# A change to a kernel

A Trainium2 kernel in Tile for eight cores. Each change is traced through the code before it is run; then its result is given, and at the end why.

## The inputs

From the reference program:

~~~python
D_MODEL = 2048
BATCH = 1
SEQ = 256
DEPTH = 1
CHUNK = 64
MEM_LEN = 256
FOX_HEADS = 8
FOX_HEAD_DIM = 128
FOX_WIDTH = FOX_HEADS * FOX_HEAD_DIM
LRU_WIDTH = 1024
LRU_BLOCKS = 8
LRU_BLOCK_DIM = LRU_WIDTH // LRU_BLOCKS
LRU_CONV = 4
LRU_C = 8.0
MEM_HEADS = 4
MEM_HEAD_DIM = 256
MEM_WIDTH = MEM_HEADS * MEM_HEAD_DIM
N_BRANCH = 3
BRANCH_WIDTH = 1024
FFN_HIDDEN = 5632
FFN_CONV = 3
Q_BLOCK = 128
EPS = 1e-6
IN_COLS = 3 * FOX_WIDTH + FOX_HEADS + 2 * LRU_WIDTH + MEM_WIDTH + N_BRANCH * D_MODEL
kernel_name = 'fox_rglru_mem_gated_hybrid'
~~~

The reference program's inputs, by name, type and shape, before any split over the cores:

~~~text
x: bfloat16 [1, 256, 2048]
mem: bfloat16 [1, 256, 2048]
g_mix: bfloat16 [1, 2048]
w_in: bfloat16 [1, 2048, 12296]
b_f: bfloat16 [1, 8]
g_q_fox: bfloat16 [1, 128]
g_k_fox: bfloat16 [1, 128]
w_lru_conv: bfloat16 [1, 4, 1024]
b_lru_conv: bfloat16 [1, 1024]
w_rg_a: bfloat16 [1, 8, 128, 128]
b_rg_a: bfloat16 [1, 8, 128]
w_rg_x: bfloat16 [1, 8, 128, 128]
b_rg_x: bfloat16 [1, 8, 128]
lru_lambda: bfloat16 [1, 1024]
g_mem: bfloat16 [1, 2048]
w_mem_kv: bfloat16 [1, 2048, 2048]
g_q_mem: bfloat16 [1, 256]
g_k_mem: bfloat16 [1, 256]
b_gate: bfloat16 [1, 3, 2048]
w_branch: bfloat16 [1, 3, 1024, 2048]
w_out: bfloat16 [1, 2048, 2048]
g_ffn: bfloat16 [1, 2048]
w_ffn_up: bfloat16 [1, 2048, 11264]
w_ffn_conv: bfloat16 [1, 3, 11264]
b_ffn_conv: bfloat16 [1, 11264]
w_ffn_down: bfloat16 [1, 5632, 2048]
~~~

## The kernel

This version passes the check below.

~~~python
import concourse.bass as bass
from concourse import mybir
from concourse.libnrt import logical_to_physical_core_id
BF = mybir.dt.bfloat16
F32 = mybir.dt.float32
ACT = mybir.ActivationFunctionType
OP = mybir.AluOpType
AX = mybir.AxisListType
EPS = 1e-6
ALL = ("core_a", "core_b", "hbm")
def input_shard_spec():
    return {
        "mem": (None, ALL, None),
        "w_lru_conv": (None, None, ALL),
        "b_lru_conv": (None, ALL),
        "w_rg_a": (None, ALL, None, None),
        "b_rg_a": (None, ALL, None),
        "w_rg_x": (None, ALL, None, None),
        "b_rg_x": (None, ALL, None),
        "lru_lambda": (None, ALL),
        "b_gate": (None, None, ALL),
        "w_branch": (None, None, None, ALL),
        "w_out": (None, None, ALL),
        "g_ffn": (None, ALL),
        "w_ffn_down": (None, None, ALL),
    }
def _phys(arm, r):
    base = arm.logical - arm.logical % 8
    return logical_to_physical_core_id(base + r, arm.node_id_4) % 8
def kernel(tc, ins, outs):
    nc = tc.nc
    out = outs[0]
    V, S, G = nc.vector, nc.scalar, nc.gpsimd
    NOSYNC = mybir.DependencyInfo(mybir.DependencyClass.NoSync, mybir.DependencyReason.DATA)
    class InOrder:
        prev = None
        def _put(self, i):
            if self.prev is not None:
                tc.add_manual_dep(i.ins, self.prev.ins.name, NOSYNC, reason="order")
            self.prev = i
            return i
        def matmul(self, *a, **k):
            return self._put(nc.tensor.matmul(*a, **k))
        def transpose(self, *a, **k):
            return self._put(nc.tensor.transpose(*a, **k))
    T = InOrder()
    pid = nc.sync.partition_id()
    w_in = ins["w_in"]
    from contextlib import ExitStack
    with ExitStack() as es:
        P = es.enter_context(tc.sbuf_pool(name="P", bufs=1))
        W = es.enter_context(tc.sbuf_pool(name="W", bufs=2))
        PS = es.enter_context(tc.psum_pool(name="PS", bufs=4))
        def mmt(name, w=512):
            return PS.tile([128, w], F32, name=name, tag="mm", bufs=4)
        def smt(name, w=512, dt=F32):
            return PS.tile([128, w], dt, name=name, tag="sm", bufs=2)
        def tpt(name, w=512):
            return PS.tile([128, w], BF, name=name, tag="tp", bufs=2)
        phases = {}
        SETS = ["natural_log_exp_and_others", "gelu_apprx_tanh_and_others"]
        def act(ph, *a, **k):
            if ph not in phases:
                ld = S.preload_act_table_set(SETS[(ph + 1) % 2])
                for i in phases.get(ph - 1, [None])[1:]:
                    tc.add_manual_dep(ld.ins, i.ins.name, NOSYNC, reason="table")
                phases[ph] = [ld]
            i = S.activation(*a, **k)
            tc.add_manual_dep(i.ins, phases[ph][0].ins.name, NOSYNC, reason="table")
            phases[ph].append(i)
            return i
        WF = P.tile([128, 8, 16], BF, name="WF")
        MEMT = P.tile([128, 8, 16, 32], BF, name="MEMT")
        QK = P.tile([128, 2, 256], F32, name="QK")
        VL = P.tile([128, 2, 256], F32, name="VL")
        LG = P.tile([128, 256], F32, name="LG")
        MQ = P.tile([128, 2, 128], F32, name="MQ")
        KV = P.tile([128, 2, 2, 256], F32, name="KV")
        EF = P.tile([128, 8, 256], BF, name="EF")
        EL = P.tile([128, 8, 256], BF, name="EL")
        EM = P.tile([128, 8, 2, 128], BF, name="EM")
        EMG = [P.tile([128, 8, 2, 128], BF, name=f"EMG{c}") for c in range(2)]
        EX = [P.tile([128, 8, 2, 128], BF, name=f"EX{c}") for c in range(2)]
        SSA = P.tile([8, 256], F32, name="SSA")
        shared = [WF, MEMT, QK, VL, LG, MQ, KV, EF, EL, EM, *EMG, *EX, SSA]
        mview = MEMT[:].rearrange("p r k t -> p (r k t)").rearrange("p (h r f) -> p h r f", h=2, r=8)
        EH = [mview[:, 0], mview[:, 1], EM[:].rearrange("p r d q -> p r (d q)"), *[e[:].rearrange("p r c q -> p r (c q)") for e in EMG]]
        EHM = EF[0:64]
        OUT = [e[:].rearrange("p r c q -> p r (c q)") for e in EX]
        ident = P.tile([128, 128], BF, name="ident")
        id32 = P.tile([128, 128], F32, name="id32")
        ones = P.tile([128, 128], BF, name="ones")
        ones32 = P.tile([128, 128], F32, name="ones32")
        tri = W.tile([128, 256], F32, name="tri", tag="t32", bufs=8)
        msk = P.tile([128, 128], F32, name="msk")
        b4 = P.tile([128, 128], F32, name="b4")
        cst = P.tile([128, 4], F32, name="cst")
        wz = W.tile([128, 512], BF, name="wz", tag="junk2", bufs=1)
        dummy = P.tile([128, 1], F32, name="dummy")
        s1 = P.tile([16, 128], BF, name="s1")
        s1m = P.tile([16, 128], BF, name="s1m")
        S.dma_start(out=s1[:], in_=ins["g_mix"][0].rearrange("(r p) -> r p", p=128))
        S.dma_start(out=s1m[:], in_=ins["g_mem"][0].rearrange("(r p) -> r p", p=128))
        V.memset(ident[:], 0.0)
        G.affine_select(out=ident[:], in_=ident[:], pattern=[[-1, 128]], compare_op=OP.not_equal, fill=1.0, base=0, channel_multiplier=1)
        V.memset(cst[:, 1:2], 1.0)
        eps_c, one_c, tiny_c = cst[:, 0:1], cst[:, 1:2], cst[:, 2:3]
        act(1, dummy[:], one_c, ACT.Ln)
        V.memset(ones[:], 1.0)
        V.memset(wz[:], 0.0)
        V.memset(cst[:, 0:1], EPS)
        V.memset(cst[:, 2:3], 1e-19)
        V.memset(cst[:, 3:4], 0.0)
        V.memset(ones32[:], 1.0)
        V.memset(b4[:], 1.0)
        V.memset(tri[:], 1.0)
        V.memset(msk[:], 0.0)
        V.tensor_copy(out=id32[:], in_=ident[:])
        memt = P.tile([128, 512], BF, name="memt")
        nc.gpsimd.dma_start(out=memt[:], in_=ins["mem"][0].rearrange("t (q d) -> (t q) d", q=4))
        G.affine_select(out=b4[:], in_=b4[:], pattern=[[-4, 32], [0, 4]], compare_op=OP.is_ge, fill=0.0, base=0, channel_multiplier=1)
        G.affine_select(out=b4[:], in_=b4[:], pattern=[[4, 32], [0, 4]], compare_op=OP.is_ge, fill=0.0, base=3, channel_multiplier=-1)
        G.affine_select(out=tri[:, 0:128], in_=tri[:, 0:128], pattern=[[1, 128]], compare_op=OP.is_ge, fill=0.0, base=0, channel_multiplier=-1)
        G.affine_select(out=msk[:], in_=msk[:], pattern=[[-1, 128]], compare_op=OP.is_ge, fill=-1e30, base=0, channel_multiplier=1)
        hist, bulk, small = [], [], []
        SYNC = mybir.DependencyInfo(mybir.DependencyClass.Sync, mybir.DependencyReason.DATA)
        gates = {}
        def wdma(dst, src, win=2, gate=None):
            bulk.append((dst, src, win, gate))
        def open_gate(name, op):
            tc.add_manual_dep(gates[name].ins, op.ins.name, SYNC, reason="let the exchange go first")
        def sdma(dst, src):
            small.append((dst, src))
        def flush(per):
            while bulk:
                dst, src, win, gate = bulk.pop(0)
                d = nc.sync.dma_start(out=dst, in_=src)
                if gate:
                    gates[gate] = d
                if len(hist) < 8:
                    win = 4
                if len(hist) >= win:
                    tc.add_manual_dep(d.ins, hist[-win].ins.name, SYNC, reason="pace")
                hist.append(d)
                for _ in range(per):
                    if small:
                        dst, src = small.pop(0)
                        nc.sync.dma_start(out=dst, in_=src)
        def wtile(name):
            return W.tile([128, 16, 256], BF, name=name, tag="w", bufs=6)
        def wload(name, src, pieces=2, gate=None, at=0):
            t = wtile(name)
            r = src.rearrange("(k p) f -> p k f", p=128)
            n = 16 // pieces
            for i in range(pieces):
                wdma(t[:, i * n:(i + 1) * n, :], r[:, i * n:(i + 1) * n, :], 4 if pieces == 4 else 2, gate if i == at else None)
            return t
        def col(w, off, n=256):
            return w[0, :, bass.ds(off, n)]
        xt = W.tile([128, 2, 2048], BF, name="xt", tag="w", bufs=6)
        xr_ = ins["x"][0].rearrange("(t p) f -> p t f", p=128)
        for i in range(4):
            nc.sync.dma_start(out=xt[:, :, i * 512:(i + 1) * 512], in_=xr_[:, :, i * 512:(i + 1) * 512])
        j256 = (pid // 2) * 256
        par = pid % 2
        wA = wload("wA", col(w_in, j256 + par * 1024), 4)
        wfl = P.tile([128, 16], BF, name="wfl")
        nc.gpsimd.dma_start(out=wfl[:].rearrange("p (k f) -> p k f", k=2),
                            in_=w_in[0, bass.ds(nc.gpsimd.partition_id() * 256, 256), 3072:3080].rearrange("(k p) f -> p k f", p=128))
        s2 = P.tile([128, 128], BF, name="s2")
        def row(r0, n, src):
            nc.gpsimd.dma_start(out=s2[r0:r0 + n, :], in_=src)
        row(16, 1, ins["g_q_fox"][:, :])
        row(17, 1, ins["g_k_fox"][:, :])
        row(15, 1, ins["lru_lambda"][:, :])
        row(8, 4, ins["w_lru_conv"][0])
        row(12, 1, ins["b_lru_conv"][:, :])
        row(13, 1, ins["b_rg_a"][0])
        row(14, 1, ins["b_rg_x"][0])
        row(0, 6, ins["b_gate"][0].rearrange("n (c p) -> (n c) p", p=128))
        row(6, 2, ins["g_ffn"][0].rearrange("(c p) -> c p", p=128))
        row(18, 2, ins["g_q_mem"][0].rearrange("(c p) -> c p", p=128))
        row(20, 2, ins["g_k_mem"][0].rearrange("(c p) -> c p", p=128))
        bft = P.tile([1, 8], BF, name="bft")
        nc.gpsimd.dma_start(out=bft[:], in_=ins["b_f"][:, :])
        wra = P.tile([128, 2, 128], BF, name="wra")
        nc.gpsimd.dma_start(out=wra[:, 0, :], in_=ins["w_rg_a"][0, 0])
        nc.gpsimd.dma_start(out=wra[:, 1, :], in_=ins["w_rg_x"][0, 0])
        s3 = P.tile([128, 128], BF, name="s3")
        cw, cb = ins["w_ffn_conv"], ins["b_ffn_conv"]
        for h in range(2):
            o = pid * 704 + h * 5632
            for v in range(4):
                src = (cw[0, v:v + 1, bass.ds(o, 704)] if v < 3 else cb[:, bass.ds(o, 704)])
                sdma(s3[h * 20 + v * 5:h * 20 + v * 5 + 5, :], src[0, 0:640].rearrange("(i p) -> i p", p=128))
                sdma(s3[40 + v:41 + v, h * 64:h * 64 + 64], src[:, 640:704])
        xown = P.tile([128, 2, 256], BF, name="xown")
        sdma(xown[:], ins["x"][0, :, bass.ds(pid * 256, 256)].rearrange("(t p) f -> p t f", p=128))
        wB = wload("wB", col(w_in, j256 + par * 1032 + 2048), 4)
        flush(0)
        wC = wload("wC", col(w_in, j256 + par * 1024 + 4104), 4)
        wKV = wload("wKV", col(ins["w_mem_kv"], j256 + par * 1024), 4, "kv", 2)
        flush(1)
        wG = [wload(f"wG{n}", col(w_in, pid * 256 + (6152 + n * 2048))) for n in range(3)]
        wbr0 = wtile("wbr0")
        wbr1 = P.tile([128, 8, 256], BF, name="wbr1")
        wbr = [wbr0[:, 0:8, :], wbr0[:, 8:16, :], wbr1[:]]
        rb = ins["w_branch"][0].rearrange("n (r p) f -> p (n r) f", p=128)
        for i in range(3):
            wdma(wbr[i], rb[:, i * 8:(i + 1) * 8, :])
        wo = wload("wo", ins["w_out"][0])
        wup = P.tile([128, 16, 2, 704], BF, name="wup")
        ru = ins["w_ffn_up"]
        for c0, c1 in ((0, 384), (384, 704)):
            for h in range(2):
                for k in range(4):
                    g = "up" if (c0, h, k) == (384, 0, 0) else None
                    wdma(wup[:, k * 4:(k + 1) * 4, h, c0:c1],
                         ru[0, k * 512:(k + 1) * 512, bass.ds(pid * 704 + h * 5632 + c0, c1 - c0)].rearrange("(k p) f -> p k f", p=128), 2 if c0 == 0 else 3, g)
        wd = []
        rd8 = ins["w_ffn_down"][0].rearrange("(r q) f -> r q f", r=8)
        for i in range(3):
            t = wtile(f"wd{i}")
            wd.append(t)
            for h in range(2):
                pc = 2 * i + h
                if pc < 5:
                    wdma(t[:, h * 8:(h + 1) * 8, :], rd8[:, pc * 128:(pc + 1) * 128, :].rearrange("r p f -> p r f"))
                else:
                    wdma(t[0:64, 8:16, :], rd8[:, 640:704, :].rearrange("r p f -> p r f"))
        flush(2)
        cc = es.enter_context(tc.collective(replica_groups=[list(range(8))], shared_outs=[t[:] for t in shared], sems=25))
        semi = iter(cc.sems)
        done = next(semi)
        sent = []
        def ag(dst, src, pat="R p f -> S p R f"):
            s = next(semi)
            inc = cc.remote_dma_broadcast_einops(dst[:], src, remote_sem=s, repeat=pat, local_sem=done)
            cc.wait_inc(s, inc, acquire=[dst[:]])
            sent.append((src, nc.gpsimd.remote_dma_broadcast_local_sem_inc))
        def p2p(plan, src_tile, acquire):
            s = next(semi)
            for arm in tc.SwitchCoreId([mybir.EngineType.Pool], n=128):
                rank, rid = arm.logical % 8, arm.pa.rid
                me, other = _phys(arm, rank), _phys(arm, rank ^ 1)
                tr, m = [], 0
                for (src, dst, to_me, ne) in plan(rank % 2):
                    mask = ((1 << ne) - 1) << m
                    m += ne
                    tr.append(bass.RemoteDMATransfer(dma_engine_mask=mask, srcs=[src], dsts=[
                        bass.Dst(dst, rid=rid, pnc=me if to_me else other, write_sem=s.sem)]))
                cc.remote_dma_fused(tr, local_sem=done)
            cc.wait_inc(s, 16, acquire=[t[:] for t in acquire], expected_ns=2000)
            sent.append((src_tile[:], 16))
        ag(WF, wfl[:])
        warm = smt("warm")
        for i in range(7):
            T.matmul(warm[:], lhsT=ones[:], rhs=wz[:], start=True, stop=True)
        g1p = tpt("g1p")
        T.transpose(g1p[:, 0:16], s1[:], ident[0:16, 0:16])
        g1 = P.tile([128, 16], F32, name="g1")
        V.tensor_copy(out=g1[:], in_=g1p[:, 0:16])
        hT = P.tile([128, 16, 256], BF, name="hT")
        ssx = P.tile([128, 2, 2], F32, name="ssx")
        for kt in range(16):
            tag = ("tp", "mm", "sm", "mm")[kt % 4]
            tp = PS.tile([128, 256], BF, name=f"xtp{kt}", tag=tag, bufs=4 if tag == "mm" else 2)
            for t in range(2):
                T.transpose(tp[:, t * 128:(t + 1) * 128], xt[:, t, kt * 128:(kt + 1) * 128], ident[:])
            if kt % 8 in (1, 4, 6):
                last_s = S.activation(hT[:, kt, :], tp[:], ACT.Copy, scale=g1[:, kt:kt + 1])
            else:
                last_v = V.tensor_scalar(hT[:, kt, :], tp[:], g1[:, kt:kt + 1], None, OP.mult)
        junk = W.tile([128, 1024], BF, name="junk", tag="t64", bufs=3)
        junkv = W.tile([128, 1024], BF, name="junkv", tag="t64", bufs=3)
        for i in range(2):
            q = S.activation(junk[:], xt[:, 0, i * 1024:(i + 1) * 1024], ACT.Square, accum_out=ssx[:, 0, i:i + 1])
            tc.add_manual_dep(q.ins, last_s.ins.name, NOSYNC, reason="order")
            last_s = q
            q = V.scalar_tensor_tensor(junkv[:], xt[:, 1, i * 1024:(i + 1) * 1024], 1.0, xt[:, 1, i * 1024:(i + 1) * 1024], OP.mult, OP.mult,
                                       accum_out=ssx[:, 1, i:i + 1])
            tc.add_manual_dep(q.ins, last_v.ins.name, NOSYNC, reason="order")
        ssx2 = P.tile([128, 2], F32, name="ssx2")
        V.tensor_reduce(ssx2[:], ssx[:], AX.X, OP.add)
        lnx = P.tile([128, 2], F32, name="lnx")
        rstdx = P.tile([128, 2], F32, name="rstdx")
        act(1, lnx[:], ssx2[:], ACT.Ln, bias=eps_c, scale=1.0 / 2048)
        rx = act(1, rstdx[:], lnx[:], ACT.Exp, scale=-0.5)
        dg = W.tile([128, 256], F32, name="dg", tag="t32", bufs=8)
        for t in range(2):
            V.tensor_scalar(dg[:, t * 128:(t + 1) * 128], id32[:], rstdx[:, t:t + 1], None, OP.mult)
        def block(name, w, rhs, hooks={}):
            ps = mmt(name)
            for u in range(32):
                if u in hooks:
                    hooks[u]()
                k, ct = u // 2, u % 2
                T.matmul(ps[:, ct * 256:(ct + 1) * 256], lhsT=w[:, k, ct * 128:(ct + 1) * 128], rhs=rhs(k),
                         start=(u == 0), stop=(u >= 30), skip_group_check=True)
            return ps
        def hk(k):
            return hT[:, k, :]
        def evac(name, ps, gate=None):
            o = W.tile([128, 2, 256], F32, name=name, tag="po", bufs=4)
            i = V.tensor_tensor(o[:], ps[:].rearrange("p (c t) -> p c t", c=2), rB2, OP.mult)
            if gate:
                open_gate(gate, i)
            return o
        def pair(o, dst):
            return lambda odd: [(o[:, odd, :], dst[:, odd, :], True, 8), (o[:, 1 - odd, :], dst[:, odd, :], False, 8)]
        pA = block("pA", wA, hk)
        rB = P.tile([128, 256], F32, name="rB")
        rB2 = rB[:].unsqueeze(1).to_broadcast([128, 2, 256])
        mloc = P.tile([128, 16, 32], BF, name="mloc")
        gm = P.tile([128, 16], F32, name="gm")
        gm4 = gm[:].rearrange("p (q j) -> p q j", q=4)
        ml4 = mloc[:].rearrange("p (q j) t -> p q j t", q=4)
        def norm_x():
            rbp = smt("rbp")
            T.matmul(rbp[:, 0:256], lhsT=ones32[:], rhs=dg[:], start=True, stop=True)
            V.tensor_copy(out=rB[:], in_=rbp[:, 0:256])
            oA = evac("oA", pA)
            p2p(pair(oA, QK), oA, [QK])
            msq = W.tile([128, 512], BF, name="msq", tag="junk2", bufs=1)
            mss = P.tile([128, 1], F32, name="mss")
            q = S.activation(msq[:], memt[:], ACT.Square, accum_out=mss[:])
            tc.add_manual_dep(q.ins, rx.ins.name, NOSYNC, reason="order")
            mbp = smt("mbp")
            T.matmul(mbp[:, 0:1], lhsT=b4[:], rhs=mss[:], start=True, stop=True)
            mln = P.tile([128, 1], F32, name="mln")
            act(1, mln[:], mbp[:, 0:1], ACT.Ln, bias=eps_c, scale=1.0 / 2048)
            act(1, mln[:], mln[:], ACT.Exp, scale=-0.5)
            V.tensor_scalar(memt[:], memt[:], mln[:], None, OP.mult)
        def mem_t():
            gmp = tpt("gmp")
            T.transpose(gmp[:, 0:16], s1m[:], ident[0:16, 0:16])
            V.tensor_copy(out=gm[:], in_=gmp[:, 0:16])
            tp = tpt("mtp")
            for jb in range(4):
                T.transpose(tp[:, jb * 128:(jb + 1) * 128], memt[:, jb * 128:(jb + 1) * 128], ident[:])
            for jb in range(4):
                V.tensor_tensor(ml4[:, :, jb, :], tp[:, jb * 128:(jb + 1) * 128].rearrange("p (t q) -> p q t", q=4),
                                gm4[:, :, jb:jb + 1].to_broadcast([128, 4, 32]), OP.mult)
            ag(MEMT, mloc[:], "R p k t -> S p R k t")
        pB = block("pB", wB, hk, {6: norm_x, 20: mem_t})
        oB = evac("oB", pB, "kv")
        p2p(pair(oB, VL), oB, [VL])
        bfp = smt("bfp")
        for t in range(2):
            for k in range(16):
                T.matmul(bfp[:, t * 8:t * 8 + 8], lhsT=hT[:, k, t * 128:(t + 1) * 128], rhs=WF[:, k // 2, (k % 2) * 8:(k % 2) * 8 + 8],
                         start=(k == 0), stop=(k == 15))
        T.matmul(bfp[:, 16:24], lhsT=ones[0:1, :], rhs=bft[:], start=True, stop=True)
        sq = W.tile([128, 2, 256], BF, name="sq", tag="junk2", bufs=1)
        sq_ = S.activation(sq[:], QK[:], ACT.Square)
        fz = P.tile([128, 6, 2, 8], F32, name="fz")
        bfb = P.tile([128, 8], F32, name="bfb")
        V.tensor_copy(out=bfb[:], in_=bfp[:, 16:24])
        V.tensor_tensor(fz[:, 0], bfp[:, 0:16].rearrange("p (t h) -> p t h", t=2), rstdx[:].unsqueeze(2).to_broadcast([128, 2, 8]), OP.mult)
        V.tensor_tensor(fz[:, 0], fz[:, 0], bfb[:].unsqueeze(1).to_broadcast([128, 2, 8]), OP.add)
        V.scalar_tensor_tensor(fz[:, 1], fz[:, 0], -1.0, fz[:, 0], OP.mult, OP.min)
        fe = act(1, fz[:, 2], fz[:, 1], ACT.Exp)
        tc.add_manual_dep(fe.ins, sq_.ins.name, NOSYNC, reason="order")
        act(1, fz[:, 3], fz[:, 2], ACT.Ln, bias=one_c)
        V.scalar_tensor_tensor(fz[:, 4], fz[:, 0], 0.0, fz[:, 3], OP.min, OP.subtract)
        lfB = W.tile([128, 2, 128], F32, name="lfB", tag="t32", bufs=8)
        V.tensor_copy(out=lfB[:], in_=fz[:, 4, :, bass.ds(V.partition_id(), 1)].to_broadcast([128, 2, 128]))
        cB0 = P.tile([128, 128], F32, name="cB0")
        cB1 = P.tile([128, 256], F32, name="cB1")
        def cumsum():
            cp = smt("cp")
            T.matmul(cp[:, 0:256], lhsT=lfB[:, 0, :], rhs=tri[:], start=True, stop=False)
            T.matmul(cp[:, 128:256], lhsT=lfB[:, 1, :], rhs=tri[:, 0:128], start=False, stop=True)
            V.tensor_tensor(cB0[:], cp[:, 0:128], msk[:], OP.subtract)
            V.tensor_copy(out=cB1[:, 0:128], in_=cp[:, 0:128])
            V.tensor_tensor(cB1[:, 128:256], cp[:, 128:256], msk[:], OP.subtract)
        g2p = tpt("g2p")
        T.transpose(g2p[:, 0:22], s2[0:22, :], ident[0:22, 0:22])
        g2 = P.tile([128, 22], F32, name="g2")
        V.tensor_copy(out=g2[:], in_=g2p[:, 0:22])
        hb = P.tile([128, 8], F32, name="hb")
        V.tensor_scalar(hb[:, 0:6], g2[:, 0:6], 0.5, None, OP.mult)
        V.tensor_scalar(hb[:, 6:8], g2[:, 13:15], 0.5, None, OP.mult)
        gqs = P.tile([128, 3], F32, name="gqs")
        V.tensor_scalar(gqs[:, 0:1], g2[:, 16:17], 128.0 ** -0.5, None, OP.mult)
        V.tensor_scalar(gqs[:, 1:3], g2[:, 18:20], 1.0 / 16, None, OP.mult)
        QKn = W.tile([128, 2, 256], F32, name="QKn", tag="t64", bufs=3)
        fox_rs = []
        def fox_n():
            np_ = smt("np")
            T.matmul(np_[:], lhsT=ones[:], rhs=sq[:].rearrange("p a b -> p (a b)"), start=True, stop=True)
            rs = W.tile([128, 2, 256], F32, name="rs", tag="t64", bufs=3)
            act(1, rs[:].rearrange("p a b -> p (a b)"), np_[:], ACT.Ln, bias=eps_c, scale=1.0 / 128)
            fox_rs.append(act(1, rs[:], rs[:], ACT.Exp, scale=-0.5))
            V.scalar_tensor_tensor(QKn[:, 0, :], QK[:, 0, :], gqs[:, 0:1], rs[:, 0, :], OP.mult, OP.mult)
            V.scalar_tensor_tensor(QKn[:, 1, :], QK[:, 1, :], g2[:, 17:18], rs[:, 1, :], OP.mult, OP.mult)
        def softmax(name, logits, n, ph):
            nm = P.tile([128, 3], F32, name=name + "m")
            pr = W.tile([128, 256], F32, name=name + "p", tag="t32", bufs=8)
            pn = W.tile([128, 256], BF, name=name + "n", tag="pn", bufs=2)
            V.tensor_reduce(nm[:, 0:1], logits, AX.X, OP.max, negate=True)
            act(ph, pr[:, 0:n], logits, ACT.Exp, bias=nm[:, 0:1], accum_out=nm[:, 1:2])
            V.reciprocal(nm[:, 2:3], nm[:, 1:2])
            V.tensor_scalar(pn[:, 0:n], pr[:, 0:n], nm[:, 2:3], None, OP.mult)
            return pn
        pns = []
        def fox_s():
            for qt in range(2):
                n = 128 * (qt + 1)
                lp = smt(f"lp{qt}")
                T.matmul(lp[:, 0:n], lhsT=QKn[:, 0, qt * 128:(qt + 1) * 128], rhs=QKn[:, 1, 0:n], start=True, stop=True)
                lg_ = W.tile([128, 256], F32, name=f"lgt{qt}", tag="t32", bufs=8)
                V.tensor_tensor(lg_[:, 0:n], lp[:, 0:n], (cB0 if qt == 0 else cB1)[:], OP.subtract)
                pns.append(softmax(f"sf{qt}", lg_[:, 0:n], n, 1))
        pC = block("pC", wC, hk, {8: fox_n, 18: cumsum})
        oC = evac("oC", pC)
        def planC(odd):
            if not odd:
                return [(oC[:, 0, :], LG[:], True, 8), (oC[:, 1, :], LG[:], False, 8)]
            r = []
            for d in range(2):
                r.append((oC[:, d, 128:256], MQ[:, d, :], True, 4))
                r.append((oC[:, d, 0:128], MQ[:, d, :], False, 4))
            return r
        p2p(planC, oC, [LG, MQ])
        vtok = P.tile([128, 2, 128], BF, name="vtok")
        xc = W.tile([128, 256], F32, name="xc", tag="t32", bufs=8)
        xcb = P.tile([128, 256], BF, name="xcb")
        def f32t(name):
            return W.tile([128, 256], F32, name=name, tag="t32", bufs=8)
        def fox_v():
            vTb = P.tile([128, 256], BF, name="vTb")
            V.tensor_copy(out=vTb[:], in_=VL[:, 0, :])
            vp = tpt("vp")
            for t in range(2):
                T.transpose(vp[:, t * 128:(t + 1) * 128], vTb[:, t * 128:(t + 1) * 128], ident[:])
            V.tensor_copy(out=vtok[:], in_=vp[:, 0:256].rearrange("p (t d) -> p t d", t=2))
        def lru_c():
            lx = VL[:, 1, :]
            cw_ = g2[:, 8:12]
            V.tensor_scalar(xc[:], lx, cw_[:, 3:4], g2[:, 12:13], OP.mult, OP.add)
            for i in range(1, 4):
                V.scalar_tensor_tensor(xc[:, i:256], lx[:, 0:256 - i], cw_[:, 3 - i:4 - i], xc[:, i:256], OP.mult, OP.add)
            V.tensor_copy(out=xcb[:], in_=xc[:])
        PT = P.tile([128, 384], BF, name="PT")
        def fox_p():
            fpt = tpt("fpt", 384)
            T.transpose(fpt[:, 0:128], pns[0][:, 0:128], ident[:])
            T.transpose(fpt[:, 128:256], pns[1][:, 0:128], ident[:])
            T.transpose(fpt[:, 256:384], pns[1][:, 128:256], ident[:])
            V.tensor_copy(out=PT[:], in_=fpt[:])
        def fox_y():
            yp = smt("yp")
            T.matmul(yp[:, 0:256], lhsT=vtok[:, 0, :], rhs=PT[:, 0:256], start=True, stop=False)
            T.matmul(yp[:, 128:256], lhsT=vtok[:, 1, :], rhs=PT[:, 256:384], start=False, stop=True)
            yf = P.tile([128, 256], BF, name="yf")
            V.tensor_copy(out=yf[:], in_=yp[:, 0:256])
            ag(EF, yf[:])
        lm = P.tile([128, 5], F32, name="lm")
        lam = g2[:, 15:16]
        V.tensor_scalar(lm[:, 0:1], lam, -1.0, None, OP.mult)
        V.tensor_tensor(lm[:, 1:2], lam, lm[:, 0:1], OP.min)
        le = act(1, lm[:, 2:3], lm[:, 1:2], ACT.Exp)
        tc.add_manual_dep(le.ins, fox_rs[0].ins.name, NOSYNC, reason="order")
        act(1, lm[:, 3:4], lm[:, 2:3], ACT.Ln, bias=one_c)
        V.scalar_tensor_tensor(lm[:, 4:5], lm[:, 0:1], 0.0, lm[:, 3:4], OP.max, OP.add)
        V.tensor_scalar(lm[:, 4:5], lm[:, 4:5], 4.0, None, OP.mult)
        lru = {}
        def lru_g():
            rp = smt("rp")
            for g in range(2):
                T.matmul(rp[:, g * 256:(g + 1) * 256], lhsT=wra[:, g, :], rhs=xcb[:], start=True, stop=True)
            tr, ti, ss, th, ux = [f32t(n) for n in ("tr", "ti", "ss", "th", "ux")]
            act(2, tr[:], rp[:, 0:256], ACT.Tanh, bias=hb[:, 6:7], scale=0.5)
            act(2, ti[:], rp[:, 256:512], ACT.Tanh, bias=hb[:, 7:8], scale=0.5)
            V.tensor_scalar(ss[:], tr[:], 1.0, lm[:, 4:5], OP.add, OP.mult)
            act(2, th[:], ss[:], ACT.Tanh)
            V.scalar_tensor_tensor(ux[:], ti[:], 1.0, xc[:], OP.add, OP.mult)
            lru.update(ss=ss, th=th, ux=ux)
        MQn = P.tile([128, 2, 128], F32, name="MQn")
        def mem_q():
            qsq = W.tile([128, 2, 128], BF, name="qsq", tag="junk2", bufs=1)
            S.activation(qsq[:], MQ[:], ACT.Square)
            qp = smt("qp")
            for d in range(2):
                T.matmul(qp[:, 0:128], lhsT=ones[:], rhs=qsq[:, d, :], start=(d == 0), stop=(d == 1))
            qrs = P.tile([128, 128], F32, name="qrs")
            act(1, qrs[:], qp[:, 0:128], ACT.Ln, bias=eps_c, scale=1.0 / 256)
            act(1, qrs[:], qrs[:], ACT.Exp, scale=-0.5)
            for d in range(2):
                V.scalar_tensor_tensor(MQn[:, d, :], MQ[:, d, :], gqs[:, 1 + d:2 + d], qrs[:], OP.mult, OP.mult)
        kvp = block("kvp", wKV, lambda k: MEMT[:, :, k, :], {0: fox_v, 4: fox_s, 6: lru_c, 26: fox_p})
        oKV = W.tile([128, 2, 256], F32, name="oKV", tag="po", bufs=4)
        V.tensor_copy(out=oKV[:], in_=kvp[:].rearrange("p (c t) -> p c t", c=2))
        p2p(lambda odd: [(oKV[:], KV[:, odd, :, :], True, 8), (oKV[:], KV[:, odd, :, :], False, 8)], oKV, [KV])
        def lru_h():
            gl = W.tile([128, 256], F32, name="gl", tag="t32", bufs=8)
            act(2, gl[:], LG[:], ACT.Gelu_apprx_tanh)
            ss, th, ux = lru["ss"], lru["th"], lru["ux"]
            dn, dl, aa = f32t("dn"), f32t("dl"), f32t("aa")
            ksq = W.tile([128, 2, 256], BF, name="ksq", tag="junk2", bufs=1)
            k_ = S.activation(ksq[:], KV[:, 0, :, :], ACT.Square)
            lru["ksq"] = ksq
            d_ = act(3, dn[:], th[:], ACT.Ln, bias=tiny_c, scale=2.0)
            tc.add_manual_dep(d_.ins, k_.ins.name, NOSYNC, reason="order")
            act(3, dl[:], th[:], ACT.Ln, bias=one_c)
            act(3, aa[:], ss[:], ACT.Exp, scale=-1.0)
            V.tensor_tensor(dn[:], dn[:], dl[:], OP.subtract)
            act(3, dn[:], dn[:], ACT.Exp, scale=0.5)
            V.scalar_tensor_tensor(ux[:], ux[:], 0.5, dn[:], OP.mult, OP.mult)
            hs = f32t("hs")
            V.tensor_tensor_scan(hs[:], aa[:], ux[:], 0.0, OP.mult, OP.add)
            yl = P.tile([128, 256], BF, name="yl")
            V.tensor_tensor(yl[:], hs[:], gl[:], OP.mult)
            ag(EL, yl[:])
        KT = W.tile([128, 2, 256], F32, name="KT", tag="t64", bufs=3)
        vmt = P.tile([128, 2, 256], BF, name="vmt")
        PTm = P.tile([128, 256], BF, name="PTm")
        pm = []
        def mem_k():
            ksq = lru["ksq"]
            kp = smt("kp")
            for d in range(2):
                T.matmul(kp[:, 0:256], lhsT=ones[:], rhs=ksq[:, d, :], start=(d == 0), stop=(d == 1))
            krs = W.tile([128, 256], F32, name="krs", tag="t64", bufs=3)
            act(3, krs[:], kp[:, 0:256], ACT.Ln, bias=eps_c, scale=1.0 / 256)
            act(3, krs[:], krs[:], ACT.Exp, scale=-0.5)
            for d in range(2):
                V.scalar_tensor_tensor(KT[:, d, :], KV[:, 0, d, :], g2[:, 20 + d:21 + d], krs[:], OP.mult, OP.mult)
        def mem_v():
            vtp = tpt("vtp")
            vmb = P.tile([128, 2, 256], BF, name="vmb")
            V.tensor_copy(out=vmb[:], in_=KV[:, 1, :, :])
            for mt in range(2):
                for d in range(2):
                    T.transpose(vtp[:, mt * 256 + d * 128:mt * 256 + (d + 1) * 128], vmb[:, d, mt * 128:(mt + 1) * 128], ident[:])
            V.tensor_copy(out=vmt[:], in_=vtp[:].rearrange("p (m d) -> p m d", m=2))
        def mem_s():
            mp = smt("mp")
            for d in range(2):
                T.matmul(mp[:, 0:256], lhsT=MQn[:, d, :], rhs=KT[:, d, :], start=(d == 0), stop=(d == 1))
            pm.append(softmax("sm", mp[:, 0:256], 256, 3))
        def mem_p():
            mpt = tpt("mpt")
            for mt in range(2):
                T.transpose(mpt[:, mt * 128:(mt + 1) * 128], pm[0][:, mt * 128:(mt + 1) * 128], ident[:])
            V.tensor_copy(out=PTm[:], in_=mpt[:, 0:256])
        def mem_y():
            ymp = smt("ymp")
            for d in range(2):
                for mt in range(2):
                    T.matmul(ymp[:, d * 128:(d + 1) * 128], lhsT=vmt[:, mt, d * 128:(d + 1) * 128], rhs=PTm[:, mt * 128:(mt + 1) * 128],
                             start=(mt == 0), stop=(mt == 1))
            ym = P.tile([128, 2, 128], BF, name="ym")
            V.tensor_copy(out=ym[:], in_=ymp[:, 0:256].rearrange("p (d q) -> p d q", d=2))
            ag(EM, ym[:], "R p d q -> S p R d q")
        tg = P.tile([128, 6, 256], BF, name="tg")
        hooks = [{0: mem_q, 5: fox_y, 10: lru_g, 12: lru_h}, {4: mem_k, 10: mem_v, 22: mem_s}, {6: mem_p, 14: mem_y}]
        zs = []
        for n in range(3):
            ps = block(f"pG{n}", wG[n], hk, hooks[n])
            z = W.tile([128, 2, 256], F32, name=f"zg{n}", tag="t64", bufs=3)
            V.tensor_tensor(z[:], ps[:].rearrange("p (c t) -> p c t", c=2), rB2, OP.mult)
            zs.append(z)
        for n in range(3):
            for ct in range(2):
                act(4, tg[:, n * 2 + ct, :], zs[n][:, ct, :], ACT.Tanh, bias=hb[:, n * 2 + ct:n * 2 + ct + 1], scale=0.5)
            V.tensor_scalar(tg[:, n * 2:n * 2 + 2, :], tg[:, n * 2:n * 2 + 2, :], 0.5, 0.5, OP.mult, OP.add)
        g3p = tpt("g3p")
        T.transpose(g3p[:, 0:44], s3[0:44, :], ident[0:44, 0:44])
        g3 = P.tile([128, 44], F32, name="g3")
        V.tensor_copy(out=g3[:], in_=g3p[:, 0:44])
        HALF = [slice(0, 128), slice(128, 256)]
        def brhs(n, k, hv):
            if n == 0:
                return EF[:, k, HALF[hv]]
            if n == 1:
                return EL[:, k, HALF[hv]]
            return EM[:, (k // 2) * 2 + hv, k % 2, :]
        def branch(hv):
            acc = None
            for n in range(3):
                ps = mmt(f"pb{hv}{n}")
                for ct in range(2):
                    for k in range(8):
                        T.matmul(ps[:, ct * 128:(ct + 1) * 128], lhsT=wbr[n][:, k, ct * 128:(ct + 1) * 128], rhs=brhs(n, k, hv),
                                 start=(k == 0), stop=(k == 7))
                g = W.tile([128, 2, 128], F32, name=f"gt{hv}{n}", tag="t32", bufs=8)
                V.tensor_tensor(g[:], tg[:, n * 2:n * 2 + 2, HALF[hv]], ps[:, 0:256].rearrange("p (c q) -> p c q", c=2), OP.mult)
                if n == 1:
                    V.tensor_tensor(g[:], g[:], acc[:], OP.add)
                if n == 2:
                    mg = W.tile([128, 2, 128], BF, name=f"mg{hv}", tag="b16", bufs=12)
                    V.tensor_tensor(mg[:], acc[:], g[:], OP.add)
                    ag(EMG[hv], mg[:], "R p c q -> S p R c q")
                acc = g
        for hv in range(2):
            branch(hv)
        px = [mmt(f"px{hv}") for hv in range(2)]
        x2T = P.tile([128, 2, 256], BF, name="x2T")
        s2q = W.tile([128, 2, 256], BF, name="s2q", tag="s2q", bufs=1)
        def px_v(hv):
            return px[hv][:, 0:256].rearrange("p (o q) -> p o q", o=2)
        for hv in range(2):
            for o in range(2):
                T.matmul(px[hv][:, o * 128:(o + 1) * 128], lhsT=xown[:, hv, o * 128:(o + 1) * 128], rhs=ident[:],
                         start=(o == 0), stop=False, skip_group_check=True)
        for hv in range(2):
            for o in range(2):
                for R in range(8):
                    for ct in range(2):
                        T.matmul(px[hv][:, o * 128:(o + 1) * 128], lhsT=wo[:, 2 * R + ct, o * 128:(o + 1) * 128], rhs=EMG[hv][:, R, ct, :],
                                 start=False, stop=(R == 7 and ct == 1), skip_group_check=True)
            xg = W.tile([128, 2, 128], BF, name=f"xg{hv}", tag="b16", bufs=12)
            x_ = V.tensor_tensor(xg[:], px_v(hv), g2[:, 6:8].unsqueeze(2).to_broadcast([128, 2, 128]), OP.mult)
            if hv == 1:
                open_gate("up", x_)
            ag(EX[hv], xg[:], "R p c q -> S p R c q")
            S.activation(s2q[:, :, HALF[hv]], px_v(hv), ACT.Square)
            V.tensor_copy(out=x2T[:, :, HALF[hv]], in_=px_v(hv))
        ssr = P.tile([1, 256], F32, name="ssr")
        r2 = P.tile([128, 256], F32, name="r2")
        def row_sums():
            sp = smt("sp")
            for o in range(2):
                T.matmul(sp[0:1, 0:256], lhsT=ones[:, 0:1], rhs=s2q[:, o, :], start=(o == 0), stop=(o == 1))
            V.tensor_copy(out=ssr[:], in_=sp[0:1, 0:256])
            ag(SSA, ssr[:], "R p f -> S (R p) f")
        def row_norm():
            sp2 = smt("sp2")
            T.matmul(sp2[:, 0:256], lhsT=ones32[0:8, :], rhs=SSA[:], start=True, stop=True)
            act(5, r2[:], sp2[:, 0:256], ACT.Ln, bias=eps_c, scale=1.0 / 2048)
            act(5, r2[:], r2[:], ACT.Exp, scale=-0.5)
        wmx = W.tile([128, 16, 2, 64], BF, name="wmx", tag="w", bufs=6)
        def up_w(kind, i, k):
            if kind == "m":
                return wmx[:, k, :, :].rearrange("p a b -> p (a b)")
            return wup[:, k, 0 if kind == "a" else 1, i * 128:(i + 1) * 128]
        order = [("a", 0), ("a", 1), ("a", 2), ("v", 0), ("v", 1), ("v", 2), ("a", 3), ("v", 3), ("a", 4), ("v", 4), ("m", 5)]
        pu = {}
        last_u = [None]
        def mm_up(t, ps, hv):
            for k in range(16):
                T.matmul(ps[:, HALF[hv]], lhsT=up_w(t[0], t[1], k), rhs=EX[hv][:, k // 2, k % 2, :], start=(k == 0), stop=(k == 15))
        def evac_up(t, ps):
            kd, i = t
            if kd == "m":
                c = [g3[:, 40 + v:41 + v] for v in range(4)]
            else:
                b = 0 if kd == "a" else 20
                c = [g3[:, b + v * 5 + i:b + v * 5 + i + 1] for v in range(4)]
            z = W.tile([128, 256], F32, name=f"z{kd}{i}", tag="t32", bufs=8)
            V.tensor_tensor(z[:], ps[:, 0:256], r2[:], OP.mult)
            u = W.tile([128, 256], F32, name=f"u{kd}{i}", tag="t32", bufs=8)
            S.activation(u[:], z[:], ACT.Identity, bias=c[3], scale=c[2])
            V.scalar_tensor_tensor(u[:, 1:256], z[:, 0:255], c[1], u[:, 1:256], OP.mult, OP.add)
            last_u[0] = V.scalar_tensor_tensor(u[:, 2:256], z[:, 0:254], c[0], u[:, 2:256], OP.mult, OP.add)
            return u
        for n, t in enumerate(order[:4]):
            pu[t] = mmt(f"pu{t[0]}{t[1]}")
            mm_up(t, pu[t], 0)
            if n == 1:
                row_sums()
        glu = {}
        for n, t in enumerate(order):
            if n >= 4:
                pu[t] = mmt(f"pu{t[0]}{t[1]}")
                mm_up(t, pu[t], 0)
            mm_up(t, pu[t], 1)
            if n == 0:
                row_norm()
            u = evac_up(t, pu[t])
            if n == 3:
                for q in range(4):
                    cpy = V.tensor_copy(out=wmx[:, q * 4:(q + 1) * 4], in_=wup[:, q * 4:(q + 1) * 4, :, 640:704])
                    tc.add_manual_dep(cpy.ins, last_u[0].ins.name, NOSYNC, reason="order")
            kd, i = t
            if kd == "m":
                ga = W.tile([128, 256], F32, name="gam", tag="t32", bufs=8)
                act(6, ga[0:64, :], u[0:64, :], ACT.Gelu_apprx_tanh)
                hm = W.tile([128, 256], BF, name="hm", tag="b16", bufs=12)
                V.tensor_tensor(hm[0:64, :], ga[0:64, :], u[64:128, :], OP.mult)
                ag(EHM, hm[0:64, :])
            elif kd == "a":
                ga = W.tile([128, 256], F32, name=f"ga{i}", tag="t32", bufs=8)
                act(6, ga[:], u[:], ACT.Gelu_apprx_tanh)
                glu[i] = ga
            else:
                h = W.tile([128, 256], BF, name=f"h{i}", tag="b16", bufs=12)
                V.tensor_tensor(h[:], glu[i][:], u[:], OP.mult)
                ag(EH[i], h[:])
        po = [mmt(f"po{t}") for t in range(2)]
        for t in range(2):
            for o in range(2):
                T.matmul(po[t][:, o * 128:(o + 1) * 128], lhsT=x2T[:, o, t * 128:(t + 1) * 128], rhs=ident[:],
                         start=(o == 0), stop=False, skip_group_check=True)
        def down(t, pc):
            w, b = (wd[2], 8) if pc == 5 else (wd[pc // 2], (pc % 2) * 8)
            for R in range(8):
                if pc == 5:
                    l, r = EHM[:, R, t * 128:(t + 1) * 128], w[0:64, b + R, :]
                else:
                    l, r = EH[pc][:, R, t * 128:(t + 1) * 128], w[:, b + R, :]
                T.matmul(po[t][:, 0:256], lhsT=l, rhs=r, start=False, stop=(pc == 5 and R == 7), skip_group_check=True)
        for t, pcs in ((1, (0,)), (0, (0, 1, 2, 3, 4, 5)), (1, (1, 2, 3, 4, 5))):
            for pc in pcs:
                down(t, pc)
            if pc == 5:
                ot = W.tile([128, 256], BF, name=f"ot{t}", tag="b16", bufs=12)
                V.tensor_copy(out=ot[:], in_=po[t][:, 0:256])
                ag(OUT[t], ot[:])
        cc.wait_inc(done, sum(n for _, n in sent), acquire_for_writing=[a for a, _ in sent], block_collective=True)
        for t in range(2):
            nc.sync.dma_start(out=out[0, t * 128:(t + 1) * 128, :].rearrange("p (r f) -> p r f", r=8), in_=OUT[t][:])
~~~

## The check

Each version is built for the chip and then run in the instruction-level simulator with its race detector on. The run must end, and the outputs must be finite and agree with the reference within bounds. A version can fail by a data race, a semaphore race, a deadlock, NaN or inf, wrong values, a read of memory that it has not written, or a refusal by the build. The simulator fills memory that was never written with NaN and refuses most reads of bytes that still belong to an earlier tile. Tile gives a tile its slot at its first write; tiles of one tag take their slots in the order in which the code first writes them, while other ready work may be reordered; a deadlock over slots is found when the kernel is built. The race detector takes semaphore waits and drains, with what follows from them, as order. Queue order serves between TensorE's matmuls and transposes, except in the row-tile case below; on another engine it does not order a compute instruction's write after an earlier compute instruction's read, whatever the distance. It also counts as data races, when nothing orders them, two engines on one PSUM bank and 32-partition quadrant, reads included; two matmuls from different row tiles of one tiling mode into one bank and quadrant; and two Pool instructions in which different Q7 cores both read or both write the same 16 partitions, the cores being counted from each operand's start partition. A wait on an engine's compute instruction covers its earlier compute instructions. Most reads of SBUF or PSUM bytes last written under another tensor's name are refused, padding included.

## Change 1, to the kernel above

~~~diff
--- before.py
+++ after.py
@@ -214,7 +214,7 @@
         for c0, c1 in ((0, 384), (384, 704)):
             for h in range(2):
                 for k in range(4):
-                    g = "up" if (c0, h, k) == (384, 0, 0) else None
+                    g = {(0, 0, 3): "mg", (0, 1, 0): "xg0", (0, 1, 2): "xg1"}.get((c0, h, k))
                     wdma(wup[:, k * 4:(k + 1) * 4, h, c0:c1],
                          ru[0, k * 512:(k + 1) * 512, bass.ds(pid * 704 + h * 5632 + c0, c1 - c0)].rearrange("(k p) f -> p k f", p=128), 2 if c0 == 0 else 3, g)
         wd = []
@@ -229,7 +229,7 @@
                 else:
                     wdma(t[0:64, 8:16, :], rd8[:, 640:704, :].rearrange("r p f -> p r f"))
         flush(2)
-        cc = es.enter_context(tc.collective(replica_groups=[list(range(8))], shared_outs=[t[:] for t in shared], sems=25))
+        cc = es.enter_context(tc.collective(replica_groups=[list(range(8))], shared_outs=[t[:] for t in shared], sems=26))
         semi = iter(cc.sems)
         done = next(semi)
         sent = []
@@ -591,7 +591,9 @@
                     V.tensor_tensor(g[:], g[:], acc[:], OP.add)
                 if n == 2:
                     mg = W.tile([128, 2, 128], BF, name=f"mg{hv}", tag="b16", bufs=12)
-                    V.tensor_tensor(mg[:], acc[:], g[:], OP.add)
+                    m_ = V.tensor_tensor(mg[:], acc[:], g[:], OP.add)
+                    if hv == 1:
+                        open_gate("mg", m_)
                     ag(EMG[hv], mg[:], "R p c q -> S p R c q")
                 acc = g
         for hv in range(2):
@@ -613,8 +615,7 @@
                                  start=False, stop=(R == 7 and ct == 1), skip_group_check=True)
             xg = W.tile([128, 2, 128], BF, name=f"xg{hv}", tag="b16", bufs=12)
             x_ = V.tensor_tensor(xg[:], px_v(hv), g2[:, 6:8].unsqueeze(2).to_broadcast([128, 2, 128]), OP.mult)
-            if hv == 1:
-                open_gate("up", x_)
+            open_gate(f"xg{hv}", x_)
             ag(EX[hv], xg[:], "R p c q -> S p R c q")
             S.activation(s2q[:, :, HALF[hv]], px_v(hv), ACT.Square)
             V.tensor_copy(out=x2T[:, :, HALF[hv]], in_=px_v(hv))
@@ -656,14 +657,14 @@
             V.scalar_tensor_tensor(u[:, 1:256], z[:, 0:255], c[1], u[:, 1:256], OP.mult, OP.add)
             last_u[0] = V.scalar_tensor_tensor(u[:, 2:256], z[:, 0:254], c[0], u[:, 2:256], OP.mult, OP.add)
             return u
-        for n, t in enumerate(order[:4]):
+        for n, t in enumerate(order[:3]):
             pu[t] = mmt(f"pu{t[0]}{t[1]}")
             mm_up(t, pu[t], 0)
             if n == 1:
                 row_sums()
         glu = {}
         for n, t in enumerate(order):
-            if n >= 4:
+            if n >= 3:
                 pu[t] = mmt(f"pu{t[0]}{t[1]}")
                 mm_up(t, pu[t], 0)
             mm_up(t, pu[t], 1)
@@ -694,21 +695,21 @@
             for o in range(2):
                 T.matmul(po[t][:, o * 128:(o + 1) * 128], lhsT=x2T[:, o, t * 128:(t + 1) * 128], rhs=ident[:],
                          start=(o == 0), stop=False, skip_group_check=True)
-        def down(t, pc):
+        def down(t, pc, c0, c1):
             w, b = (wd[2], 8) if pc == 5 else (wd[pc // 2], (pc % 2) * 8)
             for R in range(8):
                 if pc == 5:
-                    l, r = EHM[:, R, t * 128:(t + 1) * 128], w[0:64, b + R, :]
+                    l, r = EHM[:, R, t * 128:(t + 1) * 128], w[0:64, b + R, c0:c1]
                 else:
-                    l, r = EH[pc][:, R, t * 128:(t + 1) * 128], w[:, b + R, :]
-                T.matmul(po[t][:, 0:256], lhsT=l, rhs=r, start=False, stop=(pc == 5 and R == 7), skip_group_check=True)
-        for t, pcs in ((1, (0,)), (0, (0, 1, 2, 3, 4, 5)), (1, (1, 2, 3, 4, 5))):
+                    l, r = EH[pc][:, R, t * 128:(t + 1) * 128], w[:, b + R, c0:c1]
+                T.matmul(po[t][:, c0:c1], lhsT=l, rhs=r, start=False, stop=(pc == 5 and R == 7), skip_group_check=True)
+        for t, pcs, c0, c1 in ((1, (0,), 0, 256), (0, (0, 1, 2, 3, 4, 5), 0, 256), (1, (1, 2, 3, 4, 5), 0, 128), (1, (1, 2, 3, 4, 5), 128, 256)):
             for pc in pcs:
-                down(t, pc)
+                down(t, pc, c0, c1)
             if pc == 5:
-                ot = W.tile([128, 256], BF, name=f"ot{t}", tag="b16", bufs=12)
-                V.tensor_copy(out=ot[:], in_=po[t][:, 0:256])
-                ag(OUT[t], ot[:])
+                ot = W.tile([128, c1 - c0], BF, name=f"ot{t}{c0}", tag="b16", bufs=12)
+                V.tensor_copy(out=ot[:], in_=po[t][:, c0:c1])
+                ag(OUT[t][:, :, c0:c1], ot[:])
         cc.wait_inc(done, sum(n for _, n in sent), acquire_for_writing=[a for a, _ in sent], block_collective=True)
         for t in range(2):
             nc.sync.dma_start(out=out[0, t * 128:(t + 1) * 128, :].rearrange("p (r f) -> p r f", r=8), in_=OUT[t][:])
~~~

### Trace

1. The hunks, in order.
- `wup` loads: gate "up" on piece (384,0,0) goes. Pieces (0,0,3), (0,1,0) and (0,1,2) get gates "mg", "xg0" and "xg1". This touches the sync DMA queue and `gates`.
- `sems=25` becomes 26.
- `branch`: `open_gate("mg", m_)` when hv is 1.
- `px` loop: `open_gate(f"xg{hv}", x_)` for both halves.
- Up projection: three pre-issued tiles (`order[:3]`, `n >= 3`) in place of four, tag "mm", 4 banks.
- `down` takes columns c0:c1. `po[1]` is finished in two column halves; `ot` becomes `ot00`, `ot10`, `ot1128` in tag "b16" (bufs=12); `ag` now targets `OUT[t][:, :, c0:c1]`.

2. Gate names. `gates[gate] = d` is filled in `flush(2)`, which drains all of `bulk`, so "mg", "xg0" and "xg1" all exist before the first `open_gate`. `wdma(..., 2 if c0 == 0 else 3, g)` puts `g` in the fourth place, the gate. No `open_gate("up", ...)` is left, so there is no missing key. "kv" is unchanged.

3. Can a gate close a cycle? The held sync DMAs are the `wup` pieces from (0,0,3) on, and then the `wd` pieces. Does `mg1`, `xg0` or `xg1` need any of them? `mg1` reads `tg`, `wbr`, EF, EL and EM. `xg0` and `xg1` read `wo`, `xown`, `g2` and EMG. In `bulk` order, `wG`, `wbr` and `wo` all come before `wup`. Small DMAs: 2*4*2 = 16 for `s3`, plus `xown`, makes 17. `flush(1)` passes 8 bulk pieces and so 8 small ones; `flush(2)` takes 2 per piece, so the other 9 go out within the first 5 `wG` pieces. `xown` and `s3` are thus ahead of every gate.

4. Are the gated pieces reached through the engines' own order? On TensorE, `InOrder` places `branch(1)`, then both `px` groups, then `mm_up`, the first reader of `wup`. On VectorE, the `wmx` copies read `wup` but carry a dependency on `last_u[0]`, which follows `r2` and so the `px` results. Pacing looks back only: (0,0,3) waits for (0,0,1), and (0,1,0) for (0,0,2). No gate closes a cycle.

5. `sems`. Sends by `ag`: WF, MEMT, EF, EL and EM make 5, EMG 2, EX 2, SSA 1, EH 5, EHM 1, and OUT now 3, for 19. `p2p` adds 4 (QK, VL, LG/MQ, KV), and `done` 1. The total is 24, against 23 before, when 25 were asked for. The margin of two stays and `next(semi)` does not run out.

6. PSUM tag "mm". First writes go px0, px1, a0, a1, a2. a2 takes the slot of an older tile, px0, whose readers (`xg0`, the `s2q` Square, the `x2T` copy) need nothing later. Next come a0 hv1, `row_norm` and the evacuation of a0; n=1 and n=2 follow; at n=3 `puv0` is allocated and filled for both halves. Its slot was px1's. In the first trips `row_sums` runs after a1 hv0, so SSA is sent before `row_norm` needs it. Each hv1 start comes after that tile's hv0 group is complete, so clearing the bank's bits loses no sum. The reordering closes cleanly.

7. `po[1]` in halves. The seed for o=0 has start=True and clears the bank's bits; o=1 with start=False overwrites columns 128:256, whose bits are clear. `down(1, 0, 0, 256)` adds to both halves. Pieces 1 to 5 then go to 0:128 and afterwards to 128:256: each column half gets pieces 0 to 5 once. `rhs` is 128 columns wide, matching its output.

8. Does the copy of `po[1][:, 0:128]` collide with the matmuls into 128:256 of the same bank? The Trainium skill's PSUM page makes VectorE reading a bank and quadrant that TensorE is writing a collision, even at disjoint columns. Tile tracks overlap by bank within a tensor and serializes such a pair across two engines. The second half's matmuls then wait for the `ot10` copy. That costs time but is ordered, and the copy needs only earlier matmuls.

9. Destination of the split send. `OUT[1][:, :, 0:128]` and `[:, :, 128:256]` are disjoint, and the two together fill the 256 columns that the final DMA reads. The bytes are EX[1], last read as EX by the "m" `mm_up`. A peer sends OUT only after EHM has arrived from every core, and each core's EHM send follows its "m" matmuls. The overwrite is ordered.

10. Slots of tag "b16", bufs=12. The tiles in order of first write are `mg0`, `mg1`, `xg0`, `xg1` (4); `h0`, `h1`, `h2`, `h3`, `h4` (9); `hm` (10); `ot00` (11); `ot10` (12); `ot1128` (13). Before the change there were two `ot` tiles, and so 12 for 12 slots. Differing widths are no matter, since slots take the largest tile, 512 bytes per partition.

11. Can `ot1128` take over the slot of `mg0`? That requires `mg0` to be released, and Tile's release of a tile depends on all its accessors. Is the last accessor of `mg0` its broadcast? `ag` does `sent.append((src, ...))`, and the closing line is `cc.wait_inc(done, sum(n for _, n in sent), acquire_for_writing=[a for a, _ in sent], block_collective=True)`. `mg[:]` is among those acquired, so this wait is an accessor of `mg0`, and likewise of every other b16 tile: all 13 are sources of an `ag`. None of the first twelve is free before the wait.

12. Can the wait come before `ot1128`? Its count sums over all of `sent`, including the increment of the `ot1128` broadcast, and its acquired list names `ot1128` itself. That broadcast reads `ot1128`, whose first write, `V.tensor_copy(out=ot[:], in_=po[t][:, c0:c1])`, needs a slot. So the copy waits for a release, the release for the final wait, and the wait for the copy's send. The cycle is closed and does not depend on timing.

13. Test of that reading on tag "po": `oA`, `oB`, `oC` and `oKV` are four send sources with bufs=4, again one slot per source. Only b16 exceeds its count. No other tag gains a tile: "mm" rotates over tiles that no closing wait names.

14. Weighing. The gates, semaphores, reordered up tiles, column sums and bank sharing all close. One fault remains: thirteen send sources in twelve b16 slots, every one held until a final wait that itself needs the thirteenth. It is certain on every schedule and is met when slots are assigned, so a deadlock found at the build is to be expected.

Verdict before the run: it deadlocks (chance of passing: 4 in 100).

### Result

The version deadlocked.

~~~text
concourse.bass_interp.DeadlockException: Deadlock detected!
Tile ot1128_2234 (needed by I-2235, InstTensorCopy from kernel.py::711) is waiting for a slot of tag 'b16' of pool 'W' (bufs=12); all of that tag's slots are held by h0_1781, h1_1824, h2_1867, h3_1951, h4_2035, hm_2080, mg0_1450, mg1_1512, ot00_2146, ot10_2190, xg0_1556, xg1_1594.
If the tiles on a line above must be live at the same time, raise bufs= for their tag or give some of them another tag.
Core 0, ins I-2236, InstRemoteDMABroadcastHostgenTriggerAnt from kernel.py::238 deadlocked waiting for instruction I-2235, InstTensorCopy from kernel.py::711 to complete in instruction I-2236
Core 0, ins I-2237, InstRemoteWaitInc from kernel.py::239 deadlocked waiting for instruction I-2236, InstRemoteDMABroadcastHostgenTriggerAnt from kernel.py::238 to complete in instruction I-2237
Core 0, ins I-2238, InstRemoteWaitInc from kernel.py::713 deadlocked waiting for instruction I-2235, InstTensorCopy from kernel.py::711 to complete in instruction I-2238
Core 0, ins I-2238, InstRemoteWaitInc from kernel.py::713 deadlocked waiting for instruction I-2237, InstRemoteWaitInc from kernel.py::239 to start in instruction I-2238
Core 0, ins I-2240, InstDMACopy from kernel.py::715 deadlocked waiting for instruction I-2237, InstRemoteWaitInc from kernel.py::239 to complete in instruction I-2240
Core 0, ins I-2241, BassTilePoolBoundary (release boundary of pool PS) from kernel.py::50 deadlocked waiting for instruction I-2235, InstTensorCopy from kernel.py::711 to complete in instruction I-2241
Core 0, ins I-2242, BassTilePoolBoundary (release boundary of pool W) from kernel.py::50 deadlocked waiting for instruction I-2238, InstRemoteWaitInc from kernel.py::713 to complete in instruction I-2242
Core 0, ins I-2242, BassTilePoolBoundary (release boundary of pool W) from kernel.py::50 deadlocked waiting for instruction I-2235, InstTensorCopy from kernel.py::711 to complete in instruction I-2242
[cut]
~~~

## Trying a fix

Steps 10 to 12 found this: ot1128_2234, written by I-2235 at line 711, is the thirteenth b16 send source for bufs=12, and closing wait I-2238 at line 713 needs I-2235. It needs a slot outside that wait; s2q's is free after row_sums and costs no space.

~~~diff
--- before.py
+++ after.py
@@ -708,5 +708,5 @@
                 down(t, pc, c0, c1)
             if pc == 5:
-                ot = W.tile([128, c1 - c0], BF, name=f"ot{t}{c0}", tag="b16", bufs=12)
+                ot = W.tile([128, c1 - c0], BF, name=f"ot{t}{c0}", tag="s2q" if c0 else "b16", bufs=1 if c0 else 12)
                 V.tensor_copy(out=ot[:], in_=po[t][:, c0:c1])
                 ag(OUT[t][:, :, c0:c1], ot[:])
~~~

Tag b16 is back to twelve sources for twelve slots. The slot of s2q holds 1024 bytes per partition and ot1128 needs 256; its earlier tile is read last by the row_sums matmuls, long before, and is no send source. SBUF does not grow. What remains is a fault hidden until now, chiefly in the first strided broadcast destination, OUT[t][:, :, c0:c1], or in the moved gates; the trace found both sound. Chance of passing: 85 in 100.

The patched version passed the check.

The run confirms that the patch cures the fault: the build found a slot for every tile, and the split sends and moved gates passed in the same check. It proves no hunk alone, and the patched version was not run on a chip. The column halves, gates and reordered up tiles all stay. No overlap is given up, since `ot1128` reads `po[1]`, whose matmuls follow those of `row_sums` in queue order. No other printed tag needs mending.

## Why change 1 failed

Tile frees a slot only after its tile's last accessor, and the closing `cc.wait_inc` is an accessor of every source that it acquires. That wait's acquired list also names `ot1128` itself, so here a source whose slot must come from an earlier source can never be written. Before the change only two `ot` tiles existed and each "b16" source had its own slot, so the same closing line needed no reuse.

On a chip. The build stops while the instructions are being ordered, so no program exists and nothing reaches a chip.

The trace in hindsight. The forecast before the first run was right, and steps 10 to 12 decided it.

Step 3 goes too far in one phrase: `xown` and `s3` are ahead of the three new gates, but not of "every gate". The "kv" piece is the seventh of `flush(1)`, so 11 of the 17 small DMAs come after it in the code. That closes no cycle, since `oB`, which opens "kv", reads neither `xown` nor `s3`.

Step 8 rests on Tile's tracking of same-bank pairs. The patched version keeps every hunk of the change and alters only the slot of `ot1128`. Its pass therefore supports these together, for the simulator: the gates, the three pre-issued up tiles, the column halves of `po[1]` and the split sends into `OUT[1]`.

To carry over. When a change adds a broadcast source to a tag whose tiles are all named in a closing wait's `acquire_for_writing`, count those tiles against `bufs`: one more than the slots needs a slot that only that wait can free.
